# A change to a kernel

A Trainium2 kernel in raw Bass. Each change is traced through the code before it is run; then its result is given, and at the end why.

## The inputs

From the reference program:

~~~python
D_MODEL = 2048
BATCH = 1
SEQ = 256
DEPTH = 1
ATTN_WIDTH = D_MODEL // 2
ATTN_HEAD_DIM = 128
N_ATTN_HEADS = ATTN_WIDTH // ATTN_HEAD_DIM
SSM_WIDTH = D_MODEL - ATTN_WIDTH
SSM_HEAD_DIM = 64
N_SSM_HEADS = SSM_WIDTH // SSM_HEAD_DIM
N_SSM_GROUPS = 2
SSM_HEADS_PER_GROUP = N_SSM_HEADS // N_SSM_GROUPS
D_STATE = 128
SSM_CONV = 4
SSM_CHUNK = 256
SSM_CONV_CH = SSM_WIDTH + 2 * N_SSM_GROUPS * D_STATE
MOBA_BLOCK = 256
MOBA_TOPK = 3
MOBA_Q_CHUNK = 32
REL_BUCKETS = 32
REL_MAX_DIST = 128
FFN_DIM = 5632
FFN_CONV = 3
IN_COLS = 3 * ATTN_WIDTH + 2 * SSM_WIDTH + 2 * N_SSM_GROUPS * D_STATE + N_SSM_HEADS
EPS = 1e-6
D_MIX = D_MODEL
D_RWKV = D_MIX // 2
RWKV_HEAD = 64
RWKV_HEADS = D_RWKV // RWKV_HEAD
D_POOL = D_MIX - D_RWKV
POOL_WINDOWS = (2, 4, 8, 16)
N_POOL_GROUPS = len(POOL_WINDOWS)
POOL_GROUP = D_POOL // N_POOL_GROUPS
DECAY_LORA = max(32, int(round(1.8 * D_RWKV ** 0.5 / 32)) * 32)
AAA_LORA = max(32, int(round(1.8 * D_RWKV ** 0.5 / 32)) * 32)
def setup_inputs(seed=0):
    out = dict(first_inputs(seed))
    for name, value in second_inputs(seed + 1).items():
        if name != "x":
            out[name + "_2"] = value
    return out
def setup_inputs(seed=0):
    import zlib
    import numpy as np
    out = dict(_drawn_inputs(seed))
    spreads = {}
    factors = {'b_ada': 3.378,
     'norm_mix_g': 2.854,
     'attn_norm_g': 4.889,
     'conv_ssm_b': 8.0,
     'd_skip': 21.514,
     'ssm_norm_g': 4.38,
     'norm_ffn_g': 3.214,
     'conv_ffn_b': 8.0,
     'b_ada_2': 3.534,
     'w2_2': 2.808,
     'a0_2': 5.474,
     'ln_x_w_2': 5.15,
     'ln_x_b_2': 33.223,
     'pool_b_2': 21.428,
     'conv_b_2': 8.0,
     'pool_scale_2': 3.737,
     'norm2_g_2': 3.203}
    for name, (base, spread) in spreads.items():
        noise = np.random.default_rng([zlib.crc32(name.encode()), seed]).standard_normal(out[name].shape)
        drawn = base * np.exp(spread * noise) if base else spread * noise
        out[name] = jnp.asarray(drawn.astype(out[name].dtype))
    for name, factor in factors.items():
        out[name] = (out[name] * factor).astype(out[name].dtype)
    return out
~~~

## The kernel

This version passes the check below. Parts that the changes do not touch are left out, as marked.

~~~python
from contextlib import ExitStack
import numpy as np
import concourse.bass as bass
from concourse import mybir
F32 = mybir.dt.float32
F32R = mybir.dt.float32r
ALU = mybir.AluOpType
ACT = mybir.ActivationFunctionType
AX_X = mybir.AxisListType.X
P = 128
D = 2048
T = 256
KT = D // P
# ... lines 14 to 17 left out
EPS = 1e-6
# ... lines 19 to 30 left out
FFN_A, FFN_B = 12, 10
AHEAD = 4
UNIT = 2048
IN1, OUT1, UP1A, UP1B = 2, 10, 14, 26
C_LORA, C_POOL, C_RKV, OUT2, UP2A, UP2B = 36, 38, 42, 54, 70, 82
# ... lines 36 to 43 left out
U_DN1B = U_UP1B + 4 * FFN_B
U_LORA = U_DN1B + 2 * FFN_B
# ... lines 46 to 49 left out
U_DN2A = U_UP2A + 4 * FFN_A
U_UP2B = U_DN2A + 2 * FFN_A
U_DN2B = U_UP2B + 4 * FFN_B
# ... lines 53 to 56 left out
def slot_of(i, u0):
    return (u0 + i) % 4
SHIFT_M, SCALE_M, GATE_M, SHIFT_F, SCALE_F, GATE_F = (KT * i for i in range(6))
MODS = 6 * KT
# ... lines 61 to 109 left out
class Steps:
# ... lines 111 to 117 left out
    def link(self, ins):
        self.add(ins)
        self.settle()
def build_program(nc, a, out):
    with ExitStack() as ctx:
        def sem(name):
            return ctx.enter_context(nc.semaphore(name))
        def sb(stack, name, shape, dt=F32):
            return stack.enter_context(nc.sbuf_tensor(name, shape, dt))
        with ExitStack() as under:
            w_lo = sb(under, "w_lo", [P, 4, UNIT], F32R)
        w_raw = sb(ctx, "w_raw", [P, 4, UNIT])
        w_hi = sb(ctx, "w_hi", [P, 4, UNIT], F32R)
# ... lines 131 to 144 left out
        mod = sb(ctx, "mod", [P, 2 * MODS])
        gain = sb(ctx, "gain", [P, KT])
        half_shift = sb(ctx, "half_shift", [P, 1])
        ident = sb(ctx, "ident", [P, P])
        ones = sb(ctx, "ones", [P, P])
# ... lines 150 to 152 left out
        rstd = sb(ctx, "rstd", [P, 2, T])
# ... lines 154 to 156 left out
        ps = ctx.enter_context(nc.psum_tensor("ps", [P, 8, 512], F32))
        with ExitStack() as s:
            first_raw = sb(s, "first_raw", [P, 4, D])
        with ExitStack() as s:
            hid_hi = sb(s, "hid_hi", [P, 2 * FFN_A, T], F32R)
            hid_lo = sb(s, "hid_lo", [P, 2 * FFN_A, T], F32R)
            conv_y = sb(s, "conv_y", [P, 2, 4, T])
            silu_g = sb(s, "silu_g", [P, 2, T])
# ... lines 165 to 222 left out
        scratch = nc.dram_tensor("bias_rows", [HEADS, 384], F32, kind="Internal")
# ... lines 224 to 226 left out
        hi_ready, lo_ready = sem("hi_ready"), sem("lo_ready")
        units_used = sem("units_used")
# ... lines 229 to 232 left out
        sq_ready, sq_used, var_ready, root_ready, rstd_ready = (
            sem("sq_ready"), sem("sq_used"), sem("var_ready"), sem("root_ready"), sem("rstd_ready"))
        n_t, n_hi, n_lo = sem("n_t"), sem("n_hi"), sem("n_lo")
        x_ready = sem("x_normed")
        hid_tap, hid_silu, hid_prod, hid_hi_s, hid_lo_s = (
            sem("hid_tap"), sem("hid_silu"), sem("hid_prod"), sem("hid_hi_ready"), sem("hid_lo_ready"))
        down_evac = sem("down_evac")
# ... lines 240 to 244 left out
        def pcol(name, j=0, n=1, rows=P):
            return par[0:rows, PCOL[name] + j:PCOL[name] + j + n]
        def at(t3, j):
            return t3[:, bass.ds(j, 1), :].rearrange("p a t -> p (a t)")
        def col(t2, j):
            return t2[:, bass.ds(j, 1)]
        def pc(name, j):
            return par[:, bass.ds(PCOL[name] + j, 1)]
        made = {}
        def S(name):
# ... lines 255 to 265 stand in the diff
            return ps[:, b, a0:a1]
        def chunk_runs(eng, c0, c1, e0, body):
            n = (c1 - c0) // 2
            if n >= 2:
                with eng.Fori(0, n) as i:
                    body(i * 2 + c0, (e0 + c0) % 2)
# ... lines 272 to 275 left out
        def down_order(e_next):
            first = 8 * (e_next % 2)
            return [(first + j) % KT for j in range(KT)]
        block = ctx.enter_context(nc.Block())
        @block.sync
        def _(sp):
            def load_w(u, slot, first=False):
                if not first:
                    sp.wait_ge(units_used, u - 1)
                src = a["w_stream"][bass.ds(u, 1)].rearrange("a p n -> p (a n)")
                sp.dma_start(w_raw[:, slot], src).then_inc(w_loaded[slot], 16)
# ... lines 287 to 295 left out
            def load_first_ada(q):
                if q >= 4:
                    sp.wait_ge(ada_done, q - 3)
                src = a["ada_stream"][first_pair(q)]
                sp.dma_start(first_raw[:, q % 4], src).then_inc(first_loaded[q % 4], 16)
            sp.dma_start(ada_c[:], a["c"].partition_broadcast(P)).then_inc(c_in, 16)
            sp.dma_start(ones[:], a["consts"][:, CCOL["ones"]:CCOL["ones"] + P]).then_inc(con_in, 16)
# ... lines 303 to 322 left out
            for b in range(2):
# ... lines 324 to 327 left out
                src = bass.AP(tensor=scratch, offset=b * 4 * 384, ap=[[1, P], [384, 4], [1, T]])
                sp.dma_start(bias[b][:], src).then_inc(bias_in[b], 16)
            units(U_OUT1 + 4, U_LORA + 4)
            sp.wait_ge(x_ready, 16)
# ... lines 332 to 335 left out
            def load_lora_wa(i):
                src = a["lora_wa"][2 * i:2 * i + 2].rearrange("a p n -> p a n")
                sp.dma_start(lora_wa[:], src).then_inc(lora_wa_in, 16)
            def load_lora_g(i):
                src = a["lora_g"][2 * i:2 * i + 2].rearrange("a p k n -> p a k n")
                sp.dma_start(lora_g[:], src).then_inc(lora_g_in, 16)
# ... lines 342 to 367 left out
            for j in range(4):
                sp.wait_ge(x_ready, 16 + 4 * j + 4)
                sp.dma_start(out[:, 4 * j:4 * j + 4], x[:, 4 * j:4 * j + 4]).then_inc(stored, 16)
            sp.wait_ge(stored, 64)
        def ssm_head(pe, mm, h):
# ... lines 373 to 376 left out
            xs = slice(64 * h, 64 * h + 64)
# ... lines 378 to 402 left out
        def wkv_pe(pe, mm, pair, i):
# ... lines 404 to 529 left out
            for s, g, b in both:
                pe.wait_ge(S("u"), of(i, 4, 3, s))
                for k, src, n in ((0, u_tok[s], 0), (1, tok[s][:, 2], 2)):
                    for t in range(2):
                        for h, p in enumerate(HALVES):
                            for e, rows in enumerate(HALVES):
                                last = mm(ps[rows, b + h, T + t * 64:T + t * 64 + 64], src[p, t, rows],
                                          mats[s][p, 2 * e + t, n, :], start=k == 0 and t == 0, stop=k == 1 and t == 1,
                                          skip_group_check=True)
# ... lines 539 to 559 left out
        def _(pe):
            mm = nc.tensor.matmul
            pe.nop().then_inc(units_used, 2)
            def stat(s, tiles=None, b=0):
                if s:
                    pe.wait_ge(var_ready, s)
                for k in tiles or range(STATS[s]):
                    q = sq_base[s] + k
                    pe.wait_ge(sq_ready, q + 1)
                    mm(bank(b), ones[:], tmp[:, q % 4], start=k == 0, stop=k == STATS[s] - 1).then_inc(sq_used, 1)
            def three(o, hi, lo, r_hi, r_lo, first, last, **kw):
                mm(o, hi, r_hi, start=first, stop=False, **kw)
                mm(o, hi, r_lo, start=False, stop=False, **kw)
                return mm(o, lo, r_hi, start=False, stop=last, **kw)
            def chunk(u0, e0, n0, kind, n_all=UNITS, i0=0):
                def body(c, par_):
                    pe.wait_ge(act_evac, c + (e0 + 1))
                    pe.wait_ge(dve_evac, c + (e0 + 1))
                    for i in range(i0, 4):
                        pe.wait_ge(lo_ready, 4 * c + (u0 + i + 1))
                        pe.wait_ge(n_lo, min(n0 + (16 if kind == "tile" else 4 * i + 4), n_all))
                        w_h, w_l = w_hi[:, slot_of(i, u0)], w_lo[:, slot_of(i, u0)]
                        if kind == "tile":
                            for k in range(KT):
                                w = slice(k * P, k * P + P)
                                last = three(bank(4 * par_ + i), w_h[:, w], w_l[:, w], h_hi[:, k], h_lo[:, k],
                                             k == 0, k == KT - 1)
                        elif kind == "cols":
                            for kk in range(4):
                                k = 4 * i + kk
                                for j in range(4):
                                    w = slice(kk * 512 + j * P, kk * 512 + j * P + P)
                                    last = three(bank(4 * par_ + j), w_h[:, w], w_l[:, w], h_hi[:, k],
                                                 h_lo[:, k], k == 0, k == KT - 1)
                        else:
                            for kk in range(4):
                                k = 4 * i + kk
                                w = slice(kk * 512, kk * 512 + 512)
                                for j in range(2):
                                    o, t = ps[:, 4 * par_ + j, :], slice(j * P, j * P + P)
                                    mm(o, h_hi[:, k, t], w_h[:, w], start=k == 0, stop=False)
                                    mm(o, h_lo[:, k, t], w_h[:, w], start=False, stop=False)
# ... lines 602 to 608 stand in the diff
                    for i in range(4):
                        pe.wait_ge(hid_lo_s, 2 * b + (hc0 + i // 2 + 1))
                        pe.wait_ge(lo_ready, 4 * b + (u0 + i + 1))
                        w_h, w_l = w_hi[:, slot_of(i, u0)], w_lo[:, slot_of(i, u0)]
                        for j in range(16):
                            w = slice(j * P, j * P + P)
                            o = ps[:, j // 2, (j % 2) * T:(j % 2) * T + T]
                            last = three(o, w_h[:, w], w_l[:, w], at(hid_hi, 4 * b + i),
                                         at(hid_lo, 4 * b + i), first and i == 0 and j % 2 == 0, False,
# ... lines 618 to 625 stand in the diff
            def pair(u, n, k0, first, n0=None, ks=(0, 8)):
                if first and ks[0] == 0:
                    opens(n)
                pe.wait_ge(lo_ready, u + 1)
                w_h, w_l = w_hi[:, u % 4], w_lo[:, u % 4]
                for k in range(*ks):
                    if n0 is not None:
                        pe.wait_ge(n_lo, n0 + k + 1)
                    for j in range(2):
                        w = slice(k * 256 + j * P, k * 256 + j * P + P)
                        last = three(ps[:, n % 2, j * T:j * T + T], w_h[:, w], w_l[:, w], h_hi[:, k0 + k], h_lo[:, k0 + k],
                                     first and k == 0 and j == 0, False, skip_group_check=True)
                if ks[1] == 8:
                    last.then_inc(units_used, 1)
            def lora_tile(i):
                u = U_LORA + i
                pe.wait_ge(lo_ready, u + 1)
                w_h, w_l = w_hi[:, u % 4], w_lo[:, u % 4]
                o = ps[:, (C_LORA + i // 2) % 2, (i % 2) * T:(i % 2) * T + T]
                for k in range(KT):
                    if i == 0:
                        pe.wait_ge(n_lo, N_H2 + k + 1)
                    w = slice(k * P, k * P + P)
                    last = three(o, w_h[:, w], w_l[:, w], h_hi[:, k], h_lo[:, k], k == 0, k == KT - 1)
                last.then_inc(units_used, 1)
            pe.wait_ge(con_in, 16)
            stat(0)
            for k in range(KT):
                pe.wait_ge(n_lo, N_H1 + k + 1)
                pe.wait_ge(lo_ready, U_QK + k + 1)
                w_h, w_l = w_hi[:, k % 4], w_lo[:, k % 4]
# ... lines 657 to 660 left out
                last.then_inc(units_used, 1)
# ... lines 662 to 703 left out
            for b in range(2):
                pe.wait_ge(S("probs"), b + 1)
                for i in range(4):
                    for j, src in enumerate((256, 0, 128)):
                        last = nc.tensor.transpose(ps[:, 4 * b + i, j * P:j * P + P], logit[b][:, i, src:src + P], ident[:])
# ... lines 709 to 717 left out
            stat(3)
            chunk_runs(pe, 0, 4, OUT1, chunk(U_OUT1, OUT1, N_ATT, "cols", N_F1))
            stat(4)
            chunk_runs(pe, 0, FFN_A, UP1A, chunk(U_UP1A, UP1A, N_F1, "cols"))
            down(U_DN1A, 0, UP1B, 2 * FFN_A)
            pe.wait_ge(down_evac, 2)
# ... lines 724 to 732 stand in the diff
            opens(C_LORA + 1)
            lora_tile(2)
            for j in range(4):
                for h in range(2):
                    pair(U_POOL + 2 * j + h, C_POOL + j, 8 * h, h == 0)
            def rkv_first(n):
# ... lines 739 to 754 left out
            for i in range(HT // 2):
                wkv_pe(pe, mm, pair, i)
            for j in range(8):
                pair(U_OUT2 + 8 + j, OUT2 + 8 + j, 0, True, None if j else N_RWKV)
                if j >= 2:
                    stat(7, (2 * j - 4, 2 * j - 3), 7)
# ... lines 761 to 772 stand in the diff
            after = beside(i + 1)[0][0] if i < 3 else units[6]
            if i:
                hi_unit(units[1])
                evac(i, 2)
            for s, g, b in both:
                act.wait_ge(S("wk_free"), g + 1)
            for s, g, b in both:
                act.wait_ge(S("lora_mm"), g + 1)
                A(wk[s][:, 0], ps[:, b, 0:T], ACT.Sigmoid, bias=pcol("w0", g))
                A(wk[s][:, 2], ps[:, b + 1, 0:T], ACT.Sigmoid, bias=pcol("a0", g)).then_inc(S("gates"), 1)
            for s, g, b in both:
                act.wait_ge(S("kk"), g + 1)
                A(wtmp[s][:, 3], wk[s][:, 3], ACT.Square).then_inc(S("kk_sq"), 1)
            act.wait_ge(dve_evac, rkv_chunk(i, 2)[0] + 3)
            if i == 3:
                act.nop().then_inc(act_evac, 16)
# ... lines 789 to 797 left out
            for s, g, b in both:
                act.wait_ge(S("kk_floor"), g + 1)
                A(wtmp[s][:, 3], wtmp[s][:, 3], ACT.Ln, scale=float(2 ** LN_SHIFT)).then_inc(S("kk_ln"), 1)
            for s, g, b in both:
                act.wait_ge(S("kk_ln"), g + 1)
                A(wtmp[s][:, 3], wtmp[s][:, 3], ACT.Exp, scale=-0.5, bias=half_shift[:, 0:1]).then_inc(S("kk_rsqrt"), 1)
            for s, g, b in both:
# ... lines 805 to 807 left out
                A(wtmp[s][:, 0], wtmp[s][:, 0], ACT.Exp, scale=-EXPM05).then_inc(S("decay_exps"), 1)
# ... lines 809 to 832 left out
            if i == 2:
                act.wait_ge(n_t, N_RWKV + 4)
                act.wait_ge(units_used, U_OUT2 + 2)
# ... lines 836 to 839 left out
            for s, g, b in both:
                act.wait_ge(S("y_centred"), g + 1)
                A(wtmp[s][:, 0], wk[s][:, 0], ACT.Square).then_inc(S("y_sq"), 1)
            if i == 2:
                nc.scalar.copy(h_hi[:, 0:4], y_raw[:]).then_inc(n_hi, 4)
            for s, g, b in both:
                act.wait_ge(S("y_var"), g + 1)
                A(wtmp[s][:, 1], wtmp[s][:, 1], ACT.Ln).then_inc(S("y_ln"), 1)
            for s, g, b in both:
                act.wait_ge(S("y_ln"), g + 1)
                A(wtmp[s][:, 1], wtmp[s][:, 1], ACT.Exp, scale=-0.5).then_inc(S("y_rsqrt"), 1)
# ... lines 851 to 855 left out
        def _(act):
            A = nc.scalar.activation
            act.nop().then_inc(act_evac, 2)
            def hi(c, i, u0):
                if absent(c, i, u0):
                    return
                slot = slot_of(i, u0)
                act.wait_ge(w_loaded[slot], 16 * c + 16 * ((u0 + i) // 4 + 1))
                act.wait_ge(units_used, 4 * c + (u0 + i - 1))
                nc.scalar.copy(w_hi[:, slot], w_raw[:, slot]).then_inc(hi_ready, 1)
            def hi_unit(u):
                act.wait_ge(w_loaded[u % 4], 16 * (u // 4 + 1))
                if u >= 4:
                    act.wait_ge(units_used, u - 1)
# ... lines 870 to 880 stand in the diff
                    A(tmp[:, q % 4], src, ACT.Square).then_inc(sq_ready, 1)
            def root(s):
                act.wait_ge(var_ready, s + 1)
                A(rstd[:, s % 2], rstd[:, s % 2], ACT.Sqrt).then_inc(root_ready, 1)
            def norm(n0, dst, shifts):
                for k in range(len(shifts)):
                    act.wait_ge(n_t, n0 + k + 1)
                    A(h_hi[:, dst + k], tmp[:, (n0 + k) % 4], ACT.Identity, bias=shifts[k]).then_inc(n_hi, 1)
            def stream(u0, e0, c0, c1, evac, u_next):
# ... lines 890 to 900 left out
                hi(0, 0, u_next)
# ... lines 902 to 906 left out
            xs = [x[:, k] for k in range(KT)]
            zero = [pcol("zero")] * KT
            act.wait_ge(c_in, 16)
            A(ada_c[:], ada_c[:], ACT.Silu).then_inc(c_ready, 1)
# ... lines 911 to 915 left out
            for k in range(KT):
                act.wait_ge(n_t, N_H1 + k + 1)
                A(h_hi[:, k], tmp[:, k % 4], ACT.Identity, bias=mod[:, SHIFT_M + k:SHIFT_M + k + 1]).then_inc(n_hi, 1)
                if k:
                    hi_unit(U_QK + k + 1)
            act.wait_ge(units_used, U_QK + KT + 2)
# ... lines 922 to 924 left out
            def in1_evac(c, par_):
                chunk_done(c, U_IN1)
                if c == 0:
                    act.wait_ge(units_used, U_IN1 + 7)
                    act.nop().then_inc(act_evac, 1)
                elif c < 4:
                    for i in range(4):
                        j = 4 * (c - 1) + i
                        last = A(xbc[:, j], bank(4 * par_ + i), ACT.Identity, bias=pcol("ssm_cb", j),
                                 scale=pcol("ssm_cw", 4 * j + 3))
                    last.then_inc(act_evac, 1)
                elif c < 6:
                    j = 4 * (c - 4)
                    A(z_ssm[:, j:j + 4], ps[:, 4 * par_:4 * par_ + 4, 0:T], ACT.Silu).then_inc(act_evac, 1)
# ... lines 939 to 941 left out
            def in1_silu(c, par_):
                if 1 <= c < 4:
                    act.wait_ge(dve_evac, c + (IN1 + 3))
                    A(xbc[:, 4 * (c - 1):4 * c], xbc[:, 4 * (c - 1):4 * c], ACT.Silu).then_inc(S("xbc_silu"), 1)
            for c in range(1, 8):
# ... lines 947 to 952 left out
                if c == 3:
                    act.wait_ge(S("dt_in"), 1)
                    A(sp_w[:, 1], sp_w[:, 1], ACT.Exp).then_inc(S("dt_exp"), 1)
                    act.wait_ge(par_in, 16)
                    A(sp_w[:, 4, 0:1], pcol("a_log", rows=16), ACT.Exp).then_inc(S("dt_exp"), 1)
# ... lines 958 to 960 left out
            for h in range(SSM_HEADS):
                act.wait_ge(S("decay_diff"), h + 1)
                A(lm[:, h % 4], lm[:, h % 4], ACT.Exp).then_inc(S("decay"), 1)
# ... lines 964 to 969 left out
            for b in range(2):
                act.wait_ge(S("logits"), b + 1)
                A(logit[b][:], logit[b][:], ACT.Exp).then_inc(S("exps"), 1)
# ... lines 973 to 982 left out
            def skip_evac(u0):
                def f(c, par_):
                    act.nop().then_inc(act_evac, 1)
                return (f, none, none)
            def hidden(e0, u0, hc0, par_name):
                def taps(c, par_):
                    chunk_done(c, u0)
                    for i in range(4):
                        o = 16 * c + 4 * i + 16 * (hc0 % (FFN_A + FFN_B))
                        last = A(conv_y[:, par_, i], bank(4 * par_ + i), ACT.Identity, bias=pc(par_name, o + 3),
                                 scale=pc(par_name, o + 2))
                    last.then_inc(act_evac, 1)
                def silu(c, par_):
                    act.wait_ge(dve_evac, c + (e0 + 3))
                    A(silu_g[:], conv_y[:, par_, 0:2], ACT.Silu).then_inc(hid_silu, 1)
                def upper(c, par_):
                    act.wait_ge(hid_prod, c + (hc0 + 1))
                    nc.scalar.copy(hid_hi[:, bass.ds(2 * c, 2)], prod[:]).then_inc(hid_hi_s, 1)
                return (taps, silu, upper)
            def down(u0, n, u_next=None):
                hi(0, 2, u0)
                hi(0, 3, u0)
                with act.Fori(1, n // 4) as b:
                    for i in range(4):
                        hi(b, i, u0)
                if u_next is not None:
                    hi(0, 0, u_next)
                    hi(0, 1, u_next)
# ... lines 1011 to 1014 left out
            norm(N_F1, 0, [mod[:, SHIFT_F + k:SHIFT_F + k + 1] for k in range(KT)])
# ... lines 1016 to 1030 left out
            A(ada_c[:], ada_c[:], ACT.Silu).then_inc(c_ready, 1)
            chunk_runs(act, 9, 12, UP1A, up_body(UP1A, U_UP1A, ev))
            hi(0, 0, U_DN1A)
            for f in ev:
                f(11, (UP1A + 11) % 2)
            hi(0, 1, U_DN1A)
# ... lines 1037 to 1050 stand in the diff
                    dst, n = ((wa_in[:], P), (g_in[:, 0], P), (g_in[0:32, 1], 32))[i]
                    last = A(dst, ps[0:n, c % 2, (i % 2) * T:(i % 2) * T + T], ACT.Identity, scale=mu1[0:n, 24 + i:25 + i])
                last.then_inc(act_evac, 1)
            def pool_evac(j):
                g, c = 3 - j, C_POOL + j
                act.wait_ge(units_used, U_POOL + 2 * j + 4)
                nc.scalar.copy(u_pool[:, 2 * g:2 * g + 2].rearrange("p a t -> p (a t)"), ps[:, c % 2, :]).then_inc(act_evac, 1)
            def rkv_evac(i, n):
                c, u = rkv_chunk(i, n)
                act.wait_ge(units_used, u + 4)
                for s in range(2):
                    j = 8 * n + 2 * i + s
                    last = A(rkv_tile(i, n, s), ps[:, c % 2, s * T:s * T + T], ACT.Identity, scale=mu1[:, j:j + 1])
                last.then_inc(act_evac, 1)
            act.wait_ge(S("mu1"), 1)
            hi_unit(U_LORA + 2)
            hi_unit(U_POOL)
            lora_evac((0, 1), C_LORA)
            hi_unit(U_POOL + 1)
            lora_evac((2,), C_LORA + 1)
            hi_unit(U_POOL + 2)
            act.wait_ge(dve_evac, C_LORA + 4)
            A(wa_in[0:64, :], wa_in[0:64, :], ACT.Tanh).then_inc(S("lora_act"), 1)
            A(g_in[:, 0], g_in[:, 0], ACT.Sigmoid).then_inc(S("lora_act"), 1)
            A(g_in[0:32, 1], g_in[0:32, 1], ACT.Sigmoid).then_inc(S("lora_act"), 1)
# ... lines 1076 to 1086 left out
            for i in range(HT // 2):
                wkv_act(act, A, hi_unit, rkv_evac, i)
            for j in (7, 8, 9):
                hi_unit(U_OUT2 + j)
            for j in range(8):
                hi_unit(U_OUT2 + 10 + j)
                act.wait_ge(dve_evac, OUT2 + 8 + j + 3)
                for k in (2 * j, 2 * j + 1):
                    q = sq_base[7] + k
                    act.wait_ge(sq_used, q - 3)
                    A(tmp[:, q % 4], xs[k], ACT.Square).then_inc(sq_ready, 1)
            root(7)
            norm(N_F2, 0, [mod[:, MODS + SHIFT_F + k:MODS + SHIFT_F + k + 1] for k in range(KT)])
            stream(U_UP2A, UP2A, 0, FFN_A, hidden(UP2A, U_UP2A, FFN_A + FFN_B, "fcw2"), U_DN2A)
# ... lines 1101 to 1107 stand in the diff
            stt, ts, tt = V.scalar_tensor_tensor, V.tensor_scalar, V.tensor_tensor
            both = groups(i)
            units = [u[0] for u in beside(i)]
            after = beside(i + 1)[0][0] if i < 3 else units[6]
            LW, CS, RA, KK, KP, BT = ([wk[s][:, j] for s in range(2)] for j in range(6))
            BON = CS
# ... lines 1114 to 1120 left out
            for s, g, b in both:
                ts(KK[s], rkv_tile(i, 1, s), pcol("k_k", g), None, ALU.mult).then_inc(S("kk"), 1)
            if i:
                lo_unit(units[1])
# ... lines 1125 to 1134 left out
            for s, g, b in both:
                dve.wait_ge(S("kk_sum"), g + 1)
                ts(wtmp[s][:, 3], ps[:, b + 1, T:512], L2_FLOOR, None, ALU.max).then_inc(S("kk_floor"), 1)
# ... lines 1138 to 1240 left out
            for s, g, b in both:
                dve.wait_ge(S("y_sq_sum"), g + 1)
                ts(wtmp[s][:, 1], ps[:, b + 1, T:512], 1.0 / 64, GN_EPS, ALU.mult, ALU.add).then_inc(S("y_var"), 1)
# ... lines 1244 to 1253 left out
            for s, g, b in both:
                dve.wait_ge(S("g_mm"), g + 1)
                dst = y_raw[:, g] if i < 2 else wtmp[s][:, 2]
                tt(dst, wtmp[s][:, 2], ps[:, b + 2, 0:T], ALU.mult).then_inc(n_t, 1)
            for s, g, b in both:
# ... lines 1259 to 1263 left out
                dve.nop().then_inc(S("wk_free"), 1)
        @block.vector
        def _(dve):
            V = nc.vector
            stt, ts, tt = V.scalar_tensor_tensor, V.tensor_scalar, V.tensor_tensor
            steps = Steps(dve, dve_step)
            dve.nop().then_inc(dve_evac, 2)
            def lo(c, i, u0):
                if absent(c, i, u0):
                    return
                slot = slot_of(i, u0)
                dve.wait_ge(hi_ready, 4 * c + (u0 + i + 1))
                tt(w_lo[:, slot], w_raw[:, slot], w_hi[:, slot].bitcast(F32), ALU.subtract).then_inc(lo_ready, 1)
            def lo_unit(u):
                dve.wait_ge(hi_ready, u + 1)
                tt(w_lo[:, u % 4], w_raw[:, u % 4], w_hi[:, u % 4].bitcast(F32), ALU.subtract).then_inc(lo_ready, 1)
            def chunk_done(c, u0):
                dve.wait_ge(units_used, 4 * c + (u0 + 4 + 2))
# ... lines 1282 to 1284 left out
            def ada_sum(pair, rows):
                stt(out=rows, in0=rows, scalar=1.0, in1=ada_c[:], op0=ALU.mult, op1=ALU.mult,
                    accum_out=col(mod, pair)).then_inc(ada_done, 1)
# ... lines 1288 to 1290 left out
            def mod_bias(m0, n):
                dve.wait_ge(ada_done, m0 + n)
                steps.link(tt(mod[:, m0:m0 + n], mod[:, m0:m0 + n], pcol("b_ada", m0, n), ALU.add))
            def var(s, width, b=0):
                dve.wait_ge(sq_used, sq_base[s + 1])
                ts(rstd[:, s % 2], bank(b), 1.0 / width, EPS, ALU.mult, ALU.add).then_inc(var_ready, 1)
            def inverse(s):
# ... lines 1298 to 1309 stand in the diff
                            in1=h_hi[:, dst + k].bitcast(F32), op0=ALU.add, op1=ALU.subtract).then_inc(n_lo, 1)
            def gains_of(scale0, name):
                mod_bias(scale0 - KT, 2 * KT)
                steps.link(stt(out=gain[:], in0=mod[:, scale0:scale0 + KT], scalar=1.0, in1=pcol(name, 0, KT),
                               op0=ALU.add, op1=ALU.mult))
                return [gain[:, k:k + 1] for k in range(KT)]
            def finish(c, e0, evac, u_next):
                lo(0, 0, u_next)
                for f in evac:
                    f(c, (e0 + c) % 2)
                lo(0, 1, u_next)
            def stream(u0, e0, c0, c1, evac, p0, pairs, u_next=None):
# ... lines 1322 to 1324 left out
                for i in range(4):
                    if i >= 2:
                        lo(c0, i, u0)
                    some_ada(c0, i, c0 % 2)
                def body(c, par_):
                    lo(c, 0, u0)
# ... lines 1331 to 1352 left out
            xs = [x[:, k] for k in range(KT)]
# ... lines 1354 to 1380 left out
            dve.wait_ge(units_used, U_QK + KT + 2)
# ... lines 1382 to 1384 left out
            def in1_evac(c, par_):
# ... lines 1386 to 1404 left out
                elif c < 6:
                    dve.nop().then_inc(dve_evac, 1)
# ... lines 1407 to 1438 left out
            for c in range(8):
                for i in range(4):
# ... lines 1441 to 1444 left out
                    if c == 1 and i == 2:
                        dve.wait_ge(units_used, U_IN1 + 7)
                        dve.nop().then_inc(dve_evac, 1)
# ... lines 1448 to 1537 left out
            def add_to_x(u0, gate0):
                def f(c, par_):
                    chunk_done(c, u0)
                    for i in range(4):
                        last = stt(out=at(x, 4 * c + i), in0=bank(4 * par_ + i), scalar=col(mod, 4 * c + (gate0 + i)),
# ... lines 1543 to 1545 left out
            def hidden(e0, hc0, par_name):
                def taps(c, par_):
                    dve.wait_ge(act_evac, c + (e0 + 3))
                    for d in (1, 2):
                        for i in range(4):
                            o = 16 * c + 4 * i + 16 * (hc0 % (FFN_A + FFN_B))
                            last = stt(out=conv_y[:, par_, i, d:T], in0=ps[:, 4 * par_ + i, 0:T - d],
                                       scalar=pc(par_name, o + 2 - d), in1=conv_y[:, par_, i, d:T], op0=ALU.mult,
                                       op1=ALU.add)
                        if d == 1:
                            last.then_inc(hid_tap, 1)
                            dve.wait_ge(hid_tap, c + (hc0 + 1))
                    last.then_inc(dve_evac, 1)
                def product(c, par_):
                    dve.wait_ge(hid_silu, c + (hc0 + 1))
                    tt(prod[:], silu_g[:], conv_y[:, par_, 2:4], ALU.mult).then_inc(hid_prod, 1)
                def rest(c, par_):
                    dve.wait_ge(hid_hi_s, c + (hc0 + 1))
# ... lines 1564 to 1569 stand in the diff
                        if i >= first:
                            lo(b, i, u0)
                        for q in ada_after(pairs, i):
                            ada(pairs * b + (p0 + q), (p0 + q) % 2 if pairs == 2 else (pairs * b + p0 + q) % 2)
                body(0, 2)
                if pairs == 3:
                    for b in range(1, n // 4):
                        body(b, 0)
# ... lines 1578 to 1595 stand in the diff
            dve.wait_ge(dve_evac, UP1A + 2)
            var(4, D)
            inverse(4)
            norm(N_F1, 4, xs, gains_of(SCALE_F, "ffn_g"), [mod[:, SHIFT_F + k:SHIFT_F + k + 1] for k in range(KT)], 0)
            ev = hidden(UP1A, 0, "fcw")
            stream(U_UP1A, UP1A, 0, 8, ev, 80, 2)
            def up1a_body(c, par_, pairs=2):
                lo(c, 0, U_UP1A)
                lo(c, 1, U_UP1A)
                ev[0](c - 1, 1 - par_)
                lo(c, 2, U_UP1A)
# ... lines 1607 to 1609 left out
                lo(c, 3, U_UP1A)
                ev[2](c - 1, 1 - par_)
                if pairs:
                    ada(2 * c + (99 - 18), 1)
            up1a_body(8, (UP1A + 8) % 2, 0)
            dve.wait_ge(c_ready, 2)
            ada(MODS, 0)
            ada(MODS + 1, 1)
            chunk_runs(dve, 9, 12, UP1A, up1a_body)
# ... lines 1619 to 1641 stand in the diff
                dve.wait_ge(act_evac, c + 3)
                for i in tiles:
                    dst, n = ((wa_in, P), (g_in[:, 0], P), (g_in[:, 1], 32))[i]
                    last = stt(out=dst[0:n, 1:T], in0=ps[0:n, c % 2, (i % 2) * T:(i % 2) * T + T - 1],
                               scalar=pcol("mu_tail", i, rows=n), in1=dst[0:n, 1:T], op0=ALU.mult, op1=ALU.add)
                last.then_inc(dve_evac, 1)
            def pool_group(j):
                g, c = 3 - j, C_POOL + j
                dve.nop().then_inc(dve_evac, 1)
                dve.wait_ge(act_evac, c + 3)
                k = slice(2 * g, 2 * g + 2)
                src, dst = u_pool, pool_t
                for m in range(g + 1):
                    n = 1 << m
                    steps.add(tt(dst[:, k, n:T], src[:, k, n:T], src[:, k, 0:T - n], ALU.add))
                    steps.link(V.tensor_copy(dst[:, k, 0:n], src[:, k, 0:n]))
                    src, dst = dst, (pool_t2 if dst is pool_t else pool_t)
                steps.link(tt(dst[:, k], src[:, k], recip[:, g].unsqueeze(1).to_broadcast([P, 2, T]), ALU.mult))
                tt(u_pool[:, k], dst[:, k], u_pool[:, k], ALU.subtract).then_inc(S("pool_means"), 1)
            def rkv_evac(i, n):
                c, u = rkv_chunk(i, n)
                dve.wait_ge(act_evac, c + 3)
                for s in range(2):
                    dst = rkv_tile(i, n, s)
# ... lines 1666 to 1668 left out
            def add_half(j):
                dve.wait_ge(units_used, U_OUT2 + j + 3)
# ... lines 1671 to 1698 left out
            for n in range(3):
# ... lines 1700 to 1704 left out
                if n == 1:
                    dve.wait_ge(x_out, 16)
                    dve.wait_ge(S("pooled"), 1)
                    for k in range(HT):
                        ts(pool_raw[:, k], ps[:, 2 + k // 2, (k % 2) * T:(k % 2) * T + T], pcol("pool_b", k), pcol("pool_s", k),
# ... lines 1710 to 1712 left out
            dve.nop().then_inc(S("wk_free"), 2)
            steps.settle()
            for i in range(HT // 2):
                wkv_dve(dve, steps, lo_unit, rkv_evac, first_add, i)
            for j in (5, 6, 7):
                lo_unit(U_OUT2 + (7, 8, 9)[j - 5])
                add_half(j)
            for j in range(8):
                lo_unit(U_OUT2 + 10 + j)
                add_half(8 + j)
                if j < 6:
                    one_ada(WKV_ADA + j)
            var(7, D, 7)
            inverse(7)
            norm(N_F2, 7, xs, gains_of(MODS + SCALE_F, "ffn_g2"),
                 [mod[:, MODS + SHIFT_F + k:MODS + SHIFT_F + k + 1] for k in range(KT)], 0)
            ev = hidden(UP2A, FFN_A + FFN_B, "fcw2")
# ... lines 1730 to 1739 stand in the diff
                    op1=ALU.mult).then_inc(x_ready, 1)
        @block.gpsimd
        def _(pool):
            G = nc.gpsimd
            pool.wait_ge(relb_in, 16)
            G.memset(bias_row[:, 0:P - 1], NEG)
# ... lines 1746 to 1753 left out
            def load_ada(pair, slot):
                pool.wait_ge(ada_done, pair - 1)
                src = a["ada_stream"][bass.ds(pair, 1)].rearrange("a p n -> p (a n)")
                G.dma_start(ada_raw[:, slot], src).then_inc(ada_loaded[slot], 16)
            def load_adas(p0, p1):
                n = (p1 - p0) // 2
                with pool.Fori(0, n) as j:
# ... lines 1761 to 1765 left out
            pool.wait_ge(ada_done, MODS)
# ... lines 1767 to 1816 left out
    for name, w, b, order in (("fcw", "conv_ffn_w", "conv_ffn_b", g_first), ("fcw2", "conv_w_2", "conv_b_2", g_second)):
# ... lines 1818 to 1849 left out
~~~

## The check

Each version is built for the chip and then run in the instruction-level simulator with its race detector on. The run must end, and the outputs must be finite and agree with the reference within bounds. A version can fail by a data race, a semaphore race, a deadlock, NaN or inf, wrong values, a read of memory that it has not written, or a refusal by the build. The simulator fills memory that was never written with NaN and refuses most reads of bytes that still belong to an earlier tile.

## Change 1, to the kernel above

~~~diff
--- before.py
+++ after.py
@@ -255,11 +255,15 @@
             if name not in made:
                 made[name] = sem(name)
             return made[name]
-        STATS = [16, 4, 4, 8, 16, 16, 16, 16, 16]
+        STATS = [16, 4, 4, 8, 16, 0, 0, 16, 0]
         sq_base = [sum(STATS[:i]) for i in range(len(STATS) + 1)]
         N_H1, N_SSM, N_ATT, N_F1, N_H2, N_POOL, N_RWKV, N_F2 = 0, 16, 24, 32, 48, 64, 72, 80
         def first_pair(q):
             return (SHIFT_M, SCALE_M)[q % 2] + q // 2
+        def squares(k, n):
+            return conv_y[:].rearrange("p a b t -> p (a b t)")[:, 2 * T * (k % 4):2 * T * (k % 4) + n * T]
+        def square_sum(n):
+            return silu_g[:].rearrange("p a t -> p (a t)")[:, 0:n * T]
         def ada_after(pairs, i):
             return range(pairs - 4 + i, pairs - 3 + i) if 0 <= pairs - 4 + i < pairs else ()
         def bank(b, a0=0, a1=T):
@@ -602,7 +606,7 @@
                                     last = mm(o, h_hi[:, k, t], w_l[:, w], start=False, stop=k == KT - 1)
                         last.then_inc(units_used, 1)
                 return body
-            def down(u0, hc0, e_next, n):
+            def down(u0, hc0, e_next, n, name=None):
                 pe.wait_ge(act_evac, e_next + 2)
                 pe.wait_ge(dve_evac, e_next + 2)
                 def body(b, first=False):
@@ -618,8 +622,28 @@
                                          skip_group_check=True)
                         last.then_inc(units_used, 1)
                 body(0, True)
-                with pe.Fori(1, n // 4) as b:
+                with pe.Fori(1, n // 4 - (name is not None)) as b:
                     body(b)
+                if name is not None:
+                    b = n // 4 - 1
+                    pe.wait_ge(hid_lo_s, 2 * b + hc0 + 2)
+                    pe.wait_ge(lo_ready, 4 * b + u0 + 4)
+                    for j in down_order(e_next):
+                        w = slice(j * P, j * P + P)
+                        for i in range(4):
+                            w_h, w_l = w_hi[:, slot_of(i, u0)], w_lo[:, slot_of(i, u0)]
+                            last = three(ps[:, j // 2, (j % 2) * T:(j % 2) * T + T], w_h[:, w], w_l[:, w],
+                                         hid_hi[:, 4 * b + i], hid_lo[:, 4 * b + i], False, False, skip_group_check=True)
+                        last.then_inc(S(name + "_tile"), 1)
+                    pe.wait_ge(S(name + "_tile"), KT)
+                    pe.nop().then_inc(units_used, 4)
+            def sums(name, n):
+                pe.wait_ge(S(name + "_sum"), KT - 3)
+                mm(ps[:, 0, 0:n * T], ones[:], square_sum(n), start=True, stop=False)
+                for k in (KT - 2, KT - 1):
+                    pe.wait_ge(S(name + "_sq"), k + 1)
+                    last = mm(ps[:, 0, 0:n * T], ones[:], squares(k, n), start=False, stop=k == KT - 1)
+                last.then_inc(S(name + "_sums"), 1)
             def opens(n):
                 pe.wait_ge(act_evac, n + 1)
                 pe.wait_ge(dve_evac, n + 1)
@@ -724,9 +748,8 @@
             chunk_runs(pe, 0, 1, UP1B, chunk(U_UP1B, UP1B, N_F1, "cols"))
             pe.wait_ge(down_evac, 4)
             chunk_runs(pe, 1, FFN_B, UP1B, chunk(U_UP1B, UP1B, N_F1, "cols"))
-            down(U_DN1B, FFN_A, C_LORA, 2 * FFN_B)
-            stat(5)
-            stat(6)
+            down(U_DN1B, FFN_A, C_LORA, 2 * FFN_B, "mid")
+            sums("mid", 2)
             opens(C_LORA)
             lora_tile(0)
             lora_tile(1)
@@ -761,12 +784,12 @@
             stat(7, (12, 13, 14, 15), 7)
             chunk_runs(pe, 0, FFN_A, UP2A, chunk(U_UP2A, UP2A, N_F2, "cols"))
             down(U_DN2A, FFN_A + FFN_B, UP2B, 2 * FFN_A)
-            pe.wait_ge(down_evac, 10)
+            pe.wait_ge(down_evac, 6)
             chunk_runs(pe, 0, 1, UP2B, chunk(U_UP2B, UP2B, N_F2, "cols"))
-            pe.wait_ge(down_evac, 12)
+            pe.wait_ge(down_evac, 8)
             chunk_runs(pe, 1, FFN_B, UP2B, chunk(U_UP2B, UP2B, N_F2, "cols"))
-            down(U_DN2B, 2 * FFN_A + FFN_B, UP2B + FFN_B, 2 * FFN_B)
-            stat(8)
+            down(U_DN2B, 2 * FFN_A + FFN_B, UP2B + FFN_B, 2 * FFN_B, "end")
+            sums("end", 1)
         def wkv_act(act, A, hi_unit, evac, i):
             both = groups(i)
             units = [u[0] for u in beside(i)]
@@ -870,11 +893,9 @@
                 nc.scalar.copy(w_hi[:, u % 4], w_raw[:, u % 4]).then_inc(hi_ready, 1)
             def chunk_done(c, u0):
                 act.wait_ge(units_used, 4 * c + (u0 + 4 + 2))
-            def stat(s, tiles, dst_free, down_done=None):
+            def stat(s, tiles, dst_free):
                 act.wait_ge(n_lo, dst_free)
                 for k, src in enumerate(tiles):
-                    if down_done is not None and k % 4 == 0:
-                        act.wait_ge(down_evac, down_done + k // 4 + 1)
                     q = sq_base[s] + k
                     if q >= 4:
                         act.wait_ge(sq_used, q - 3)
@@ -1037,14 +1058,24 @@
             down(U_DN1A, 2 * FFN_A, U_UP1B)
             stream(U_UP1B, UP1B, 0, FFN_B, hidden(UP1B, U_UP1B, FFN_A, "fcw"), U_DN1B)
             down(U_DN1B, 2 * FFN_B)
+            def tile_squares(name, n, order):
+                for k, j in enumerate(order):
+                    act.wait_ge(S(name + "_out"), k + 1)
+                    if k >= 4:
+                        act.wait_ge(S(name + "_sum"), max(k - 4, 1))
+                    dst = squares(k, n)
+                    last = A(dst[:, 0:T], x[:, j], ACT.Square)
+                    if n == 2:
+                        last = A(dst[:, T:2 * T], x[:, j], ACT.Square, scale=pcol("final_g", j))
+                    last.then_inc(S(name + "_sq"), 1)
+            tile_squares("mid", 2, down_order(C_LORA))
+            root(5)
+            root(6)
             hi_unit(U_LORA)
+            shifts = [mod[:, MODS + SHIFT_M + k:MODS + SHIFT_M + k + 1] for k in range(KT)]
+            norm(N_H2, 0, shifts[0:4])
             hi_unit(U_LORA + 1)
-            stat(5, [x[:, k] for k in down_order(C_LORA)], N_F1 + 16, down_done=4)
-            root(5)
-            act.wait_ge(x_ready, 16)
-            stat(6, xs, N_F1 + 16)
-            root(6)
-            norm(N_H2, 0, [mod[:, MODS + SHIFT_M + k:MODS + SHIFT_M + k + 1] for k in range(KT)])
+            norm(N_H2 + 4, 4, shifts[4:KT])
             def lora_evac(tiles, c):
                 act.wait_ge(units_used, U_LORA + tiles[-1] + 3)
                 for i in tiles:
@@ -1101,7 +1132,7 @@
             down(U_DN2A, 2 * FFN_A, U_UP2B)
             stream(U_UP2B, UP2B, 0, FFN_B, hidden(UP2B, U_UP2B, 2 * FFN_A + FFN_B, "fcw2"), U_DN2B)
             down(U_DN2B, 2 * FFN_B)
-            stat(8, [x[:, k] for k in down_order(0)], N_F2 + 16, down_done=12)
+            tile_squares("end", 1, down_order(0))
             root(8)
         def wkv_dve(dve, steps, lo_unit, evac, add_half, i):
             V = nc.vector
@@ -1298,12 +1329,14 @@
                 dve.wait_ge(root_ready, s + 1)
                 V.reciprocal(rstd[:, s % 2], rstd[:, s % 2]).then_inc(rstd_ready, 1)
                 dve.wait_ge(rstd_ready, s + 1)
-            def norm(n0, s, src, gains, shifts, dst):
+            def norm(n0, s, src, gains, shifts, dst, lo_unit=None, unit=None):
                 for k0 in range(0, len(src), 4):
                     dve.wait_ge(n_lo, n0 + k0)
                     for k in range(k0, k0 + 4):
                         stt(out=tmp[:, (n0 + k) % 4], in0=src[k], scalar=gains[k], in1=rstd[:, s % 2], op0=ALU.mult,
                             op1=ALU.mult).then_inc(n_t, 1)
+                    if unit is not None and k0 == 0:
+                        lo_unit(unit)
                     for k in range(k0, k0 + 4):
                         dve.wait_ge(n_hi, n0 + k + 1)
                         stt(out=h_lo[:, dst + k], in0=tmp[:, (n0 + k) % 4], scalar=shifts[k],
@@ -1564,6 +1597,19 @@
                     tt(hid_lo[:, bass.ds(2 * c, 2)], prod[:], hid_hi[:, bass.ds(2 * c, 2)].bitcast(F32),
                        ALU.subtract).then_inc(hid_lo_s, 1)
                 return (taps, product, rest)
+            def down_by_tile(gate0, order, name, n):
+                def add_square(k):
+                    dve.wait_ge(S(name + "_sq"), k + 1)
+                    if k > 1:
+                        dve.wait_ge(S(name + "_sum"), k - 1)
+                    tt(square_sum(n), square_sum(n) if k > 1 else squares(0, n), squares(k, n), ALU.add).then_inc(S(name + "_sum"), 1)
+                for k, j in enumerate(order):
+                    dve.wait_ge(S(name + "_tile"), k + 1)
+                    stt(out=x[:, j], in0=ps[:, j // 2, (j % 2) * T:(j % 2) * T + T], scalar=mod[:, gate0 + j:gate0 + j + 1],
+                        in1=x[:, j], op0=ALU.mult, op1=ALU.add).then_inc(S(name + "_out"), 1)
+                    if k >= 3:
+                        add_square(k - 2)
+                dve.wait_ge(S(name + "_out"), KT)
             def down(u0, n, gate0, p0, pairs, e_next, done, u_next=None):
                 def body(b, first):
                     for i in range(4):
@@ -1578,18 +1624,17 @@
                 else:
                     with dve.Fori(1, n // 4) as b:
                         body(b, 0)
-                if u_next is not None:
-                    lo(0, 0, u_next)
-                if done % 8 == 4:
-                    mod_bias(gate0, KT)
+                if done is None:
+                    return
+                lo(0, 0, u_next)
+                mod_bias(gate0, KT)
                 dve.wait_ge(units_used, u0 + n + 2)
                 for k, j in enumerate(down_order(e_next)):
                     last = stt(out=x[:, j], in0=ps[:, j // 2, (j % 2) * T:(j % 2) * T + T], scalar=mod[:, gate0 + j:gate0 + j + 1],
                                in1=x[:, j], op0=ALU.mult, op1=ALU.add)
                     if k % 4 == 3:
                         last.then_inc(down_evac, 1)
-                if u_next is not None:
-                    lo(0, 1, u_next)
+                lo(0, 1, u_next)
                 dve.wait_ge(down_evac, done)
             mod_bias(GATE_M, KT)
             stream(U_OUT1, OUT1, 0, 4, add_to_x(U_OUT1, GATE_M), 64, 4, U_UP1A)
@@ -1619,23 +1664,28 @@
             finish(11, UP1A, ev, U_DN1A)
             down(U_DN1A, 2 * FFN_A, GATE_F, 104, 3, UP1B, 4, U_UP1B)
             stream(U_UP1B, UP1B, 0, FFN_B, hidden(UP1B, FFN_A, "fcw"), 122, 2, U_DN1B)
-            down(U_DN1B, 2 * FFN_B, GATE_F, 142, 3, C_LORA, 8)
-            lo_unit(U_LORA)
-            lo_unit(U_LORA + 1)
-            var(5, D)
-            inverse(5)
-            for k in range(KT):
-                stt(out=x[:, k], in0=x[:, k], scalar=pcol("final_g", k), in1=rstd[:, 1], op0=ALU.mult,
-                    op1=ALU.mult).then_inc(x_ready, 1)
-            dve.wait_ge(x_ready, 16)
+            down(U_DN1B, 2 * FFN_B, GATE_F, 142, 3, C_LORA, None)
+            gains = gains_of(MODS + SCALE_M, "mix_g2")
+            steps.link(tt(gain[:], gain[:], pcol("final_g", 0, KT), ALU.mult))
             steps.link(ts(mu1[:], pcol("mu", 0, 27), -1.0, 1.0, ALU.mult, ALU.add))
             dve.nop().then_inc(S("mu1"), 1)
             steps.add(ts(ka1[:], pcol("k_a", 0, HT), -1.0, 1.0, ALU.mult, ALU.add))
             steps.add(V.memset(half_shift[:], 0.5 * LN_SHIFT * LN2))
-            var(6, D)
+            down_by_tile(GATE_F, down_order(C_LORA), "mid", 2)
+            dve.wait_ge(S("mid_sums"), 1)
+            steps.link(ts(rstd[:, 1], ps[:, 0, 0:T], EPS / D, EPS * EPS, ALU.mult, ALU.add))
+            stt(out=rstd[:, 1], in0=ps[:, 0, T:512], scalar=1.0 / D, in1=rstd[:, 1], op0=ALU.mult,
+                op1=ALU.add).then_inc(var_ready, 1)
+            ts(rstd[:, 0], ps[:, 0, 0:T], 1.0 / D, EPS, ALU.mult, ALU.add).then_inc(var_ready, 1)
+            inverse(5)
+            shifts = [mod[:, MODS + SHIFT_M + k:MODS + SHIFT_M + k + 1] for k in range(KT)]
+            norm(N_H2, 5, xs[0:4], gains[0:4], shifts[0:4], 0, lo_unit, U_LORA)
+            norm(N_H2 + 4, 5, xs[4:KT], gains[4:KT], shifts[4:KT], 4)
+            lo_unit(U_LORA + 1)
             inverse(6)
-            norm(N_H2, 6, xs, gains_of(MODS + SCALE_M, "mix_g2"),
-                 [mod[:, MODS + SHIFT_M + k:MODS + SHIFT_M + k + 1] for k in range(KT)], 0)
+            for k in range(KT):
+                stt(out=x[:, k], in0=x[:, k], scalar=pcol("final_g", k), in1=rstd[:, 0], op0=ALU.mult,
+                    op1=ALU.mult).then_inc(x_ready, 1)
             def one_ada(pair):
                 ada(pair, pair % 2)
             def lora_evac(tiles, c):
@@ -1730,10 +1780,12 @@
             stream(U_UP2A, UP2A, 0, 8, ev, 176, 2)
             chunk_runs(dve, 8, 12, UP2A, plain_body(U_UP2A, ev))
             finish(11, UP2A, ev, U_DN2A)
-            down(U_DN2A, 2 * FFN_A, MODS + GATE_F, 0, 0, UP2B, 12, U_UP2B)
+            down(U_DN2A, 2 * FFN_A, MODS + GATE_F, 0, 0, UP2B, 8, U_UP2B)
             stream(U_UP2B, UP2B, 0, FFN_B, hidden(UP2B, 2 * FFN_A + FFN_B, "fcw2"), 0, 0, U_DN2B)
-            down(U_DN2B, 2 * FFN_B, MODS + GATE_F, 0, 0, 0, 16)
-            var(8, D)
+            down(U_DN2B, 2 * FFN_B, MODS + GATE_F, 0, 0, 0, None)
+            down_by_tile(MODS + GATE_F, down_order(0), "end", 1)
+            dve.wait_ge(S("end_sums"), 1)
+            ts(rstd[:, 0], bank(0), 1.0 / D, EPS, ALU.mult, ALU.add).then_inc(var_ready, 1)
             inverse(8)
             for k in range(KT):
                 stt(out=x[:, k], in0=x[:, k], scalar=pcol("final_g2", k), in1=rstd[:, 0], op0=ALU.mult,
~~~

### Trace

1. Hunks in order.
- `STATS` zeroes entries 5, 6 and 8; helpers `squares` (4 slots of 2T in `conv_y`) and `square_sum` (`silu_g`) appear.
- PE `down` gains `name`: its last block runs tile by tile over banks 0-7, raising `<name>_tile`, then 4 on `units_used`.
- PE `sums` writes bank 0.
- PE stat(5), (6), (8) become `sums`; its `down_evac` waits become 6 and 8.
- ACT `stat` loses `down_done`; `tile_squares` replaces stats 5, 6 and 8; the N_H2 norm is split 4+12 around `hi_unit(U_LORA + 1)`.
- DVE `norm` can place a `lo_unit`; `down_by_tile` is new; `down` returns early when `done is None`.
- The DVE middle section computes both variances from one sum, norms from raw x, then scales x. The end section matches.

2. Counters. `sq_base` = 0,16,20,24,32,48,48,48,64,64. PE stat(7) issues q=48..63, ACT starts by waiting `sq_used` 45, and `var(7)` waits 64. `var_ready`: five from stats 0-4, two in the middle (7), one from var(7) (8), one at the end (9). PE stat(7) waits 7, root(8) waits 9, and `inverse` counts likewise. `down_evac`: DN1A gives 1-4, DN2A gives 5-8; waits 2, 4, 6, 8. These agree.

3. Units of the last block. For DN1B n=20, so PE runs b=0, Fori(1,4), then b=4. It waits `hid_lo_s` 8+hc0+2 and `lo_ready` 16+u0+4, the old i=3 values. Can four units be ready together? Before the nop `units_used` is u0+18. `hi` for b=4, i=3 waits 16+u0+2 = u0+18, just met. After `wait_ge(S(name + "_tile"), KT)`, the nop adds 4, giving U_LORA+2. Load U_LORA+3 needs exactly U_LORA+2. No cycle. Because the nop follows a wait on the matmuls' own semaphore, it does not signal early.

4. Squares ring. ACT k=4 rewrites slot 0 after sum≥1; add_square(1) read squares 0 and 1. k=5 also waits 1; k=6 waits 2; k=15 waits 11, and slot 3 held square 11, read by add 11. DVE step k=3 runs add 1 (sq≥2), step 15 runs add 13 (sq≥14). ACT k=15 needs sum 11, made at DVE step 13. No deadlock. PE sums 0..13 through `square_sum` after sum≥13, then 14 and 15 after sq≥15, 16: all sixteen tiles, and N=512 fits one bank. Add k waits sum k-1, so the same-engine read-after-write on `silu_g` has its semaphore.

5. Old tenants of `conv_y` and `silu_g`. The last product was read by DVE before its later `_out` increments, and ACT waits `_out` first. New tenants: the printed sync code waits `x_ready` 16 before the lora loads, and x_ready now follows `mid_sums`. Other phase buffers are allocated in lines left out. `mu1` and `ka1` are now written while PE may still read `hid_hi`; their placement is unseen, so nothing is charged there.

6. Arithmetic. The old product of scales is 1/sqrt(mean(g²x²) + eps·(m+eps)), with m = S0/D. The new `rstd[:, 1]` is S1/D + EPS·S0/D + EPS², then root and reciprocal. Equal. `gain` is multiplied by `final_g`; the norm reads raw x with s=5 (slot 1); x is later scaled with slot 0, which is 1/sqrt(m+eps). `gains_of` waits `ada_done` MODS+32=128, below the pairs already issued. GATE_F is biased in DN1A and MODS+GATE_F in DN2A, so the early return skips no bias. Values hold.

7. Removed waits. The old `x_ready` 16 guarded reads of normalised x by norm; norm now reads raw x, covered by `wait_ge(S(name + "_out"), KT)`. ACT's `n_lo` wait guarded tmp, which it no longer writes. `h_hi` is rewritten only after n_t, after mid_sums, after PE's earlier reads. Lora tile 0 reuses bank 0 after `n_lo` N_H2+1, after DVE's reads of the sums. ACT makes unit U_LORA before norm 0-3, while DVE issues its four tmp products before waiting for that unit: no crossing.

8. PSUM in the tile-wise last block. PE, k=0: 12 matmuls into `ps[:, 0, 0:256]`, the last raising `mid_tile` to 1. Its next instruction, k=1, writes `ps[:, j // 2, (j % 2) * T:...]` = `ps[:, 0, 256:512]`. The only waits before the j loop are `hid_lo_s` and `lo_ready`; none stands inside. DVE at k=0 waits `mid_tile` 1 and reads `in0=ps[:, 0, 0:256]`. Is the read ordered against tile 1's matmuls? They raise the semaphore to 2, which DVE asks for only at k=1, and PE waits on nothing from DVE. So a VectorE read and TensorE writes share bank 0 and all four quadrants.

9. Does disjointness of columns save it? The Trainium skill's PSUM page says a TensorE write with a VectorE read in one bank and quadrant at once is a collision, disjoint columns included, and that guarding goes by bank × quadrant. Time: tile 1 takes twelve matmuls of 256 columns, and DVE's read may start as that run begins, once the operand wait is met. Middle trip k=6/7: bank 3, same pattern. At k=15 PE has no later tile in bank 7, but k=14's read meets tile 15's writes. Odd k reads may meet the next bank, which is harmless unless DVE lags. Eight pairs per call, and again in "end".

10. Contrast with the removed path: DVE waited `units_used, u0 + n + 2` before any bank was read, after every matmul. Printed evacuations such as `lora_evac((0, 1), C_LORA)` also wait for both halves of a bank. That shield is what `mid_tile` drops.

11. `sums` itself: bank 0 is overwritten after sum≥13, when DVE has issued tile 15 and finished bank 0 long before; clean. fp32 operands from SBUF into PSUM are legal, and the [P,1] `scale=pcol(...)` is legal for ScalarE.

12. Weighing. Semaphore counts, ring reuse, algebra and unit flow hold. What remains is the half-bank hand-off in DN1B's last block, present on any schedule close to the real timing and met before anything in "end". If conflicts were judged only by overlapping bytes, the version would go through, since the two halves are disjoint. The forecast is an unordered PSUM bank access between TensorE and VectorE, first at bank 0 with `mid_tile` 1.

Verdict before the run: it fails with a data race (chance of passing: 42 in 100).

### Result

The version failed with a data race.

~~~text
PsumBankConflict: PSUM bank conflict (core 0): DVE READ(ps) and the earlier PE WRITE(ps) both use PSUM bank 0, partitions 0-31, and nothing orders them: the earlier instruction is PE instruction #9080 and engine DVE is only synchronized with PE instructions through #9068.
Prior Instruction I-5062 :  PE Matmult out=[dt.float32@ps_set+256:[[4096, 128], [1, 256]]] in=[dt.float32r@hid_hi_set+4864:[[6144, 128], [1, 256]], dt.float32r@w_lo_set+128:[[8192, 128], [1, 128]]] start_tensor_calc=False stop_tensor_calc=False tile_size=(128, 128) tile_position=(0, 0)  update:S[mid_tile]++1
Current Instruction I-16628 : DVE TensorScalarPtr wait:S[mid_tile]>=1 out=[dt.float32@x_set:[[4096, 128], [1, 256]]] in=[dt.float32@ps_set:[[4096, 128], [1, 256]], dt.float32@mod_set+80:[[192, 128], [1, 1]], dt.float32@x_set:[[4096, 128], [1, 256]]] op0=AluOpType.mult reverse0=False op1=AluOpType.add reverse1=False apply_transpose=False is_tensor_scalar_addr=False is_scalar_tensor_tensor=True is_tensor_tensor_scan=False negate_second_output=False  update:S[mid_out]++1
~~~

## Trying a fix

Steps 8 and 9 found it: PE #9080, I-5062, writes column 256 of bank 0, while I-16628 waits only for `mid_tile` 1. The DVE wait must count both tiles of a bank. PE needs no stall, and the same line also cures "end".

~~~diff
--- before.py
+++ after.py
@@ -1605,5 +1605,5 @@
                     tt(square_sum(n), square_sum(n) if k > 1 else squares(0, n), squares(k, n), ALU.add).then_inc(S(name + "_sum"), 1)
                 for k, j in enumerate(order):
-                    dve.wait_ge(S(name + "_tile"), k + 1)
+                    dve.wait_ge(S(name + "_tile"), k // 2 * 2 + 2)
                     stt(out=x[:, j], in0=ps[:, j // 2, (j % 2) * T:(j % 2) * T + T], scalar=mod[:, gate0 + j:gate0 + j + 1],
                         in1=x[:, j], op0=ALU.mult, op1=ALU.add).then_inc(S(name + "_out"), 1)
~~~

Both `down_order` lists start at 0, so k and k+1 with k even share a bank, and the wait becomes 2, 2, 4, 4 up to 16. PE never waits for DVE inside the tile loop, so no cycle arises, and its later matmuls use other banks until `sums` waits for 13 additions. The remaining risk is a fault behind the first, such as buffers of the next phase laid over `conv_y` or `silu_g` in left-out lines; this looks less likely than a pass. Chance of passing: 79 in 100.

The patched version passed the check.

The pass confirms that waiting for both tiles of a bank cures the conflict, in simulation only, as the patched version was not run on a chip. It gives up DVE's overlap with the second tile of the same bank. "must count both tiles" is too strong: a PE wait on `_out` before each odd tile would also order them. "end" shares the line. The fear of overlaid buffers was a guess at left-out lines.

## Why change 1 failed

The rule is the message's, and the Trainium skill's PSUM page states it too: guard by bank × quadrant, not by address. Before the change, `dve.wait_ge(units_used, u0 + n + 2)` stood ahead of every read. The fault is real on a chip as well: where the two accesses overlap in time, they raise `PSUM_COLLISION` and the read mostly returns wrong data. On a chip this kernel was not run.

The trace in hindsight. The forecast was right, and for the reported cause: steps 8 and 9 decided it. The message bears out both, and the twelve-matmul count (9080 − 9068).

Step 9 has one false clause: odd k reads are "harmless unless DVE lags". A lagging DVE is harmless there too, because after the odd tile PE does not return to that bank in this block. Bank 0 is next rewritten by `sums`, after `_sum` reaches 13.

Step 12's doubt about byte-only checking is settled: the checker goes by bank. The pass of the patched version supports, in the simulator only, the counts and algebra of steps 2 to 7. The placement of `mu1` in step 5 and the loads after `x_ready` rest on left-out lines.

To carry over. When one completion wait over a whole PSUM region is split into a semaphore per output tile, check whether two tiles share a 2 KiB bank in the same 32-partition quadrant; if the tensor engine does not wait for the reader between them, the reader must wait until it has finished every tile of that bank and quadrant, even if the columns are disjoint.
